# A change to a kernel

A Trainium2 kernel in raw Bass. Each change is traced through the code before it is run; then its result is given, and at the end why.

## The inputs

From the reference program:

~~~python
D_MODEL = 1024
BATCH = 1
SEQ = 256
DEPTH = 1
N_META = 16
BLOCK = 128
WINDOW = 128
ATTN_PAD = BLOCK - N_META
ATTN_WIDTH = D_MODEL // 2
HEAD_DIM = 64
N_Q_HEADS = ATTN_WIDTH // HEAD_DIM
N_KV_HEADS = 2
GQA = N_Q_HEADS // N_KV_HEADS
KV_WIDTH = N_KV_HEADS * HEAD_DIM
SSM_WIDTH = D_MODEL - ATTN_WIDTH
SSM_CH = 16
SSM_GROUPS = SSM_WIDTH // SSM_CH
SSM_STATE = 64
DT_MIN = 0.001
DT_MAX = 0.1
IN_WIDTH = ATTN_WIDTH + 2 * KV_WIDTH + SSM_WIDTH
PEER_HEADS = 8
PEER_N_KEYS = 128
PEER_EXPERTS = PEER_N_KEYS * PEER_N_KEYS
PEER_TOPK = 16
PEER_DK = 256
PEER_HALF = PEER_DK // 2
PEER_CHUNK = 256
NORM_EPS = 1e-6
MASK_VALUE = -1e30
DEPTH_2 = 2
A_HEADS = D_MODEL // (2 * HEAD_DIM)
B_HEADS = D_MODEL // (4 * HEAD_DIM)
C_HEADS = D_MODEL // (2 * HEAD_DIM)
D_HEADS = D_MODEL // (2 * HEAD_DIM)
D_KV_HEADS = D_HEADS // 4
A_W = A_HEADS * HEAD_DIM
B_W = B_HEADS * 2 * HEAD_DIM
C_W = C_HEADS * HEAD_DIM
D_W = D_HEADS * HEAD_DIM
D_KV_W = D_KV_HEADS * HEAD_DIM
MOBA_TOPK = 3
def setup_inputs(seed=0):
    out = dict(first_inputs(seed))
    for name, value in second_inputs(seed + 1).items():
        if name != "x":
            out[name + "_2"] = value
    return out
def setup_inputs(seed=0):
    import zlib
    import numpy as np
    out = dict(_drawn_inputs(seed))
    spreads = {}
    factors = {'q_norm_g': 3.518,
     'k_norm_g': 3.047,
     'attn_sinks': 38.056,
     'ssm_a_re': 8.0,
     'ssm_glu_b': 5.324,
     'attn_out_g': 3.241,
     'ssm_out_g': 3.164,
     'norm2_g': 3.062,
     'qkn_e_2': 6.618,
     'lam_e_2': 3.998,
     'subln_e_2': 4.211,
     'ln_o_2': 3.708,
     'qkn_o_2': 8.0,
     'phi_pe_2': 7.138}
    for name, (base, spread) in spreads.items():
        noise = np.random.default_rng([zlib.crc32(name.encode()), seed]).standard_normal(out[name].shape)
        drawn = base * np.exp(spread * noise) if base else spread * noise
        out[name] = jnp.asarray(drawn.astype(out[name].dtype))
    for name, factor in factors.items():
        out[name] = (out[name] * factor).astype(out[name].dtype)
    return out
~~~

## The kernel

This version passes the check below. Parts that the changes do not touch are left out, as marked.

~~~python
from contextlib import ExitStack
import numpy as np
import concourse.bass as bass
from concourse import mybir
ALU = mybir.AluOpType
ACT = mybir.ActivationFunctionType
AX = mybir.AxisListType
F32 = mybir.dt.float32
U32 = mybir.dt.uint32
P = 128
D = 1024
KT = D // P
SEQ = 256
QT = SEQ // P
META = 16
TOK = META + SEQ
DH = 64
# ... lines 18 to 23 left out
SG = 32
SC = 16
SN = 64
ST = SG * SN // P
SPAN = META + P
PH = 8
NKEY = 128
TOPK = 16
TWO_PI = 2.0 * np.pi
TWO_PI_HI = 6.28125
TWO_PI_LO = TWO_PI - TWO_PI_HI
ROUND = 12582912.0
COLS = {}
# ... lines 37 to 49 stand in the diff
NROWS = _n
TILE = [("glu_w", 0, 512), ("w_out", 0, 512), ("w_out", 512, 512)]
TILE += [("w_query", c, CHUNK) for c in range(0, 2048, CHUNK)]
LOADS = [("w_in", 768, 512), ("w_in", 512, 256), ("w_in", 0, 512)] + QT * TILE
# ... lines 54 to 60 left out
class Weights:
# ... lines 62 to 65 left out
        self.next = 0
        self.done_with = {}
    def free(self, i, sem, value):
        self.done_with[i] = (sem, value)
# ... lines 70 to 79 left out
    def wait(self, pe, i):
        pe.wait_ge(self.loaded[i % RING], 16 * (i // RING + 1))
    def at(self, i, k, a, b):
        return self.ring[:, i % RING, k, a:b]
class Signal:
    def __init__(self, sem):
        self.sem, self.total = sem, 0
class Span:
    def __init__(self, signal):
        self.of, self.base = signal, signal.total
    def add(self, n=1):
        self.of.total += n
        return self.of.sem, n
    def at(self, n):
        return self.of.sem, self.base + n
class Chain:
    def __init__(self, eng, sem):
        self.eng, self.sem, self.n = eng, sem, 0
    def step(self, ins):
        self.mark(ins)
        self.wait()
    def mark(self, ins):
        self.n += 1
        ins.then_inc(*self.sem.add())
    def wait(self, behind=0):
        if self.n > behind:
            self.eng.wait_ge(*self.sem.at(self.n - behind))
def bc(ap, n):
    return ap.unsqueeze(2).to_broadcast([ap.shape[0], ap.shape[1], n])
def bm(ap, n):
    return ap.unsqueeze(1).to_broadcast([ap.shape[0], n, ap.shape[1]])
class Room:
    def __init__(self, nc, at, end):
        self.nc, self.start, self.at, self.end = nc, at, at, end
# ... lines 114 to 119 left out
class Tensors:
# ... lines 121 to 123 left out
    def sem(self, name):
        if name not in self.signals:
            self.signals[name] = Signal(self.core.enter_context(self.nc.semaphore(name)))
        return Span(self.signals[name])
    def col(self, name):
        return self.cols[:, slice(*COLS[name])]
    def row(self, name):
        return self.rows[:, slice(*ROWS[name])]
class Stage:
# ... lines 133 to 136 left out
    def sem(self, name):
        return self.t.sem(name)
    def __enter__(self):
        self.mark = self.t.room.at
        return self
    def __exit__(self, *a):
        self.t.room.at = self.mark
# ... lines 144 to 148 left out
def beside(main, other, per):
    owed = 0.0
    for _ in main:
        owed += per
        while owed >= 1.0:
            next(other, None)
            owed -= 1.0
        yield
def one_by_one(*stages):
    for stage in stages:
        yield from stage()
def paced(*stages):
    for stage, rate in stages:
        lane, owed, live = stage(), 0.0, True
        while live:
            owed += rate
            while owed >= 1.0 and live:
                owed -= 1.0
                live = next(lane, lane) is not lane
            yield
def run(lane):
    for _ in lane:
        pass
def norm1(t, T):
    turned, placed, rooted, normed = (t.sem(x) for x in ("n_turned", "n_placed", "n_rooted", "n_normed"))
    rows, c0 = (META, 0) if T == 2 else (P, META + T * P)
    x = t.xm[:, :] if T == 2 else t.X[:, T, :]
    xn = t.xmn[:, :] if T == 2 else t.HN[:, T, :]
    banks = ((t.PS[0], t.PS[1]), (t.PS[3], t.PS[4]), (t.PS[2],))[T]
    per = KT // len(banks)
    def act():
        t.act.wait_ge(t.constants, 32)
        t.act.wait_ge(t.tokens[T], 16)
        t.ach.step(t.act.activation(xn, x, ACT.Square, accum_out=t.ssq[0:rows, T:T + 1]))
        t.act.activation(t.root[0:rows, T:T + 1], t.ssq[0:rows, T:T + 1], ACT.Sqrt, bias=t.col("eps")[0:rows],
                         scale=1.0 / D).then_inc(*rooted.add())
        yield
        t.act.wait_ge(*normed.at(1))
        t.act.activation(xn, x, ACT.Copy, scale=t.rstd[0:rows, T:T + 1]).then_inc(*normed.add())
        yield
    def pe():
        yield
        t.pe.wait_ge(*normed.at(2))
        for h, bank in enumerate(banks):
            for k in range(per):
                ins = t.pe.transpose(bank[:, k * rows:(k + 1) * rows], xn[:, (per * h + k) * P:(per * h + k + 1) * P],
                                     t.ident[0:rows, 0:rows])
            ins.then_inc(*turned.add())
        yield
    def dve():
        t.dve.wait_ge(*rooted.at(1))
        t.dve.reciprocal(t.rstd[0:rows, T:T + 1], t.root[0:rows, T:T + 1]).then_inc(*normed.add())
        yield
        yield
        for h, bank in enumerate(banks):
            t.dve.wait_ge(*turned.at(h + 1))
            t.dve.tensor_tensor(t.XT[:, per * h:per * h + per, c0:c0 + rows],
                                bank[:, 0:per * rows].rearrange("p (k m) -> p k m", k=per),
                                bc(t.col("norm1")[:, per * h:per * h + per], rows), ALU.mult).then_inc(*placed.add())
        t.placed1[T] = placed.at(len(banks))
        yield
# ... lines 210 to 216 stand in the diff
        t.w.wait(t.pe, 0)
        for a in range(4):
# ... lines 219 to 233 stand in the diff
    c0 = META + T * P
# ... lines 235 to 250 stand in the diff
        yield
# ... lines 252 to 271 stand in the diff
        t.qkv_ready[T] = copied.at(n)
        yield
    return steps(pe(), act())
def head_norm1(t, T):
    squared, rooted, normed, turned, placed = (
        t.sem(x) for x in ("h_squared", "h_rooted", "h_normed", "h_turned", "h_placed"))
# ... lines 278 to 294 left out
    def dve():
# ... lines 296 to 306 left out
        t.dch.wait()
        t.dve.tensor_tensor(hd(t.qx[:, :]), hd(t.qn[:, T, :]), bc(t.hrs[:, 0:8], DH), ALU.mult).then_inc(*normed.add())
# ... lines 309 to 327 left out
        t.heads_ready[T] = placed.at(3 if T == 0 else 2)
        yield
    def pe():
# ... lines 331 to 337 stand in the diff
        for a in range(4):
            ins = t.pe.transpose(t.PS[2][:, a * P:(a + 1) * P], t.qx[:, a * P:(a + 1) * P], t.ident[:, :])
        ins.then_inc(*turned.add())
# ... lines 341 to 351 left out
def attention1(t, T):
    scored, least, expd, sunk, turned, placed, mixed, written = (
        t.sem(x) for x in ("a_scored", "a_least", "a_expd", "a_sunk", "a_turned", "a_placed", "a_mixed", "a_written"))
# ... lines 355 to 361 left out
    def pe():
        t.pe.wait_ge(*t.heads_ready[T])
        t.pe.wait_ge(*t.qkv_ready[1])
        def scores(h):
# ... lines 366 to 373 left out
            ins.then_inc(*scored.add())
# ... lines 375 to 402 left out
    def dve():
        if T == 0:
            t.dve.wait_ge(t.late, 32)
            t.dch.step(t.dve.tensor_scalar(t.nsink[:, :], t.row("sinks"), -1.0, None, ALU.mult))
        yield
        for i in range(NU + 5):
            if i < NU:
                t.dve.wait_ge(*scored.at(i + 1))
# ... lines 411 to 414 left out
            if i == NU:
                t.dve.wait_ge(*least.at(NU))
                t.dve.tensor_tensor(t.adsk[:, :], t.amn[:, :], t.nsink[:, :], ALU.subtract).then_inc(*sunk.add())
# ... lines 418 to 427 left out
    def act():
        for i in range(NU + 5):
            if 4 <= i <= NU + 3:
# ... lines 431 to 437 left out
                t.act.activation(t.apt[0:META, h % 2, n, :], t.PS[2][0:META, n * P:(n + 1) * P],
                                 ACT.Copy).then_inc(*placed.add())
# ... lines 440 to 451 left out
def mix_attention(t, T):
    rooted, turned, placed, summed, added = (
        t.sem(x) for x in ("m_rooted", "m_turned", "m_placed", "m_summed", "m_added"))
    f = load_of("w_out", T)
    banks = (t.PS[3], t.PS[2])
    def pe():
        t.pe.wait_ge(*t.attn_ready[T])
        t.pe.wait_ge(*t.heads_ready[1])
        for a in range(4):
            ins = t.pe.transpose(t.PS[2][:, a * P:(a + 1) * P], t.attn[T][:, a * P:(a + 1) * P], t.ident[:, :])
        ins.then_inc(*turned.add())
        yield
        yield
        for c in range(2):
            t.pe.wait_ge(*placed.at(1))
            t.w.wait(t.pe, f + c)
            for k in range(4):
                ins = t.pe.matmul(banks[c][:, :], t.mT[:, k, :], t.w.at(f + c, k, 0, 512), start=k == 0, stop=k == 3)
            ins.then_inc(*summed.add())
            yield
    def act():
        t.act.wait_ge(*t.attn_ready[T])
        t.ach.step(t.act.activation(t.zs[:, :, :].rearrange("p a m -> p (a m)"), t.attn[T][:, :], ACT.Square,
                                    accum_out=t.ssq[:, 3:4]))
        t.act.activation(t.root[:, 3:4], t.ssq[:, 3:4], ACT.Sqrt, bias=t.col("eps"),
                         scale=1.0 / 512).then_inc(*rooted.add())
        yield
    def dve():
        yield
        t.dve.wait_ge(*turned.at(1))
        t.dve.tensor_tensor(t.mT[:, :, :], t.PS[2][:, :].rearrange("p (a m) -> p a m", a=4),
                            bc(t.col("mix")[:, 0:4], P), ALU.mult).then_inc(*placed.add())
        t.dve.wait_ge(*rooted.at(1))
        t.dch.step(t.dve.reciprocal(t.rstd[:, 3:4], t.root[:, 3:4]))
        yield
        yield
        for c in range(2):
            t.dve.wait_ge(*summed.at(c + 1))
            t.dve.scalar_tensor_tensor(t.X[:, T, c * 512:(c + 1) * 512], banks[c][:, :], t.rstd[:, 3:4],
                                       t.X[:, T, c * 512:(c + 1) * 512], ALU.mult, ALU.add).then_inc(*added.add())
# ... lines 492 to 508 stand in the diff
                         scale=-6.283185).then_inc(*sines.add())
        t.sines = sines.at(2)
        yield
    def dve():
        ch = t.dch
        t.dve.wait_ge(*dts.at(1))
        ch.step(t.dve.tensor_tensor(th, li, dt_, ALU.mult))
        t.dve.tensor_tensor(u1, lr, dt_, ALU.mult).then_inc(*turns.add())
        ch.step(t.dve.tensor_scalar(kk, th, 1.0 / TWO_PI, ROUND, ALU.mult, ALU.add))
        ch.step(t.dve.tensor_scalar(kk, kk, ROUND, None, ALU.subtract))
# ... lines 519 to 530 stand in the diff
        ch.step(t.dve.tensor_tensor(nr, mag, COS[:, :, 1], ALU.mult))
        ch.step(t.dve.tensor_scalar(nr, nr, 1.0, None, ALU.subtract))
        ch.mark(t.dve.tensor_tensor(ni, mag, SIN[:, :, 1], ALU.mult))
# ... lines 534 to 537 left out
        for o, a, b, op in ((cfr, nr, ni, ALU.add), (cfi, ni, nr, ALU.subtract)):
            ch.mark(t.dve.tensor_tensor(u1, a, lr, ALU.mult))
# ... lines 540 to 559 left out
def ssm(t, T):
    W = SPAN if T == 0 else P
    c0 = 0 if T == 0 else SPAN
    off = W - P
# ... lines 564 to 566 left out
    driven, rotated, scanned, back, read, kept, geld, gated, sigd, closed = (
        t.sem(x) for x in ("s_driven", "s_rotated", "s_scanned", "s_back", "s_read", "s_kept", "s_geld",
                           "s_gated", "s_sigd", "s_closed"))
    COS, SIN, rT = t.COS, t.SIN, t.r2
# ... lines 571 to 582 stand in the diff
                ins = t.pe.matmul(drive_b[j % 2][:, x * W:(x + 1) * W], b[r:r + 32, j // 4, :],
                                  t.uT[r:r + 32, j // 4, c0:c0 + W], start=True, stop=True)
            ins.then_inc(*driven.add())
        def out(j):
            a, r = divmod(j, 4)
            if j == 0:
                t.pe.wait_ge(*t.folded)
            if r == 0:
                if a >= 2:
                    t.pe.wait_ge(*geld.at(a - 1))
                t.pe.matmul(y[a], t.diagd[:, a, :], t.uT[:, a, c0 + off:c0 + W], start=a < 2, stop=False,
# ... lines 594 to 599 left out
        def gates(a):
            t.pe.wait_ge(*geld.at(a + 1))
            if a == 0:
                t.w.wait(t.pe, g)
            for o in range(4):
# ... lines 605 to 613 stand in the diff
            yield
            if j >= 8 and j % 4 == 0:
                gates(j // 4 - 2)
            yield
        gates(3)
        t.w.free(g, *gated.at(4))
        yield
    def dve():
        t.dve.wait_ge(*t.sines)
        if T == 1:
            t.dve.wait_ge(*t.state_ready)
            t.dve.wait_ge(*t.scores_ready[0])
        def rotate(j):
# ... lines 627 to 629 left out
            t.dve.tensor_tensor(b4, p, bm(SIN[:, j, 0:W], 2), ALU.mult).then_inc(*rotated.add())
        def scan(j):
            m = t.mag[:, j:j + 1].to_broadcast([P, W])
            if j >= 2 and T == 0:
                t.dve.wait_ge(*kept.at(j - 1))
            for x in range(2):
                start = 0.0 if T == 0 else t.state[:, x, j:j + 1]
                ins = t.dve.tensor_tensor_scan(rT[:, j % 2, x, 0:W], m, v2[:, x, :], start, ALU.mult, ALU.add)
                t.dch.mark(ins) if x == 0 else ins.then_inc(*scanned.add())
        def add(j):
            t.dch.wait()
            t.dve.wait_ge(*rotated.at(j + 1))
            t.dve.wait_ge(*scanned.at(j))
            t.dch.mark(t.dve.tensor_tensor(v2[:, 0, :], a4[:, 0, :], b4[:, 1, :], ALU.add))
            t.dch.mark(t.dve.tensor_tensor(v2[:, 1, :], a4[:, 1, :], b4[:, 0, :], ALU.subtract))
# ... lines 645 to 652 left out
        for j in range(ST + 1):
# ... lines 654 to 663 left out
            t.dch.wait()
            yield
        for _ in range(4):
# ... lines 667 to 675 left out
    def pool():
        if T == 1:
            return
        for j in range(ST + 1):
            yield
            if j >= 1:
                t.pool.wait_ge(*scanned.at(j))
                t.pool.tensor_copy(t.last[:, :, j - 1], rT[:, (j - 1) % 2, :, W - 1]).then_inc(*kept.add())
# ... lines 684 to 687 left out
        t.pool.wait_ge(*kept.at(ST))
        for o, a, b in ((0, lr, sc), (1, li, ss), (2, lr, ss), (3, li, sc)):
            t.pch.mark(t.pool.tensor_tensor(t.st4[:, o, :], a, b, ALU.mult))
        t.pch.wait()
        t.pool.tensor_tensor(t.state[:, 0, :], t.st4[:, 0, :], t.st4[:, 1, :], ALU.subtract).then_inc(*kept.add())
        t.pool.tensor_tensor(t.state[:, 1, :], t.st4[:, 2, :], t.st4[:, 3, :], ALU.add).then_inc(*kept.add())
# ... lines 694 to 711 left out
def close_mixer(t, T):
    squared, summed, rooted, added, turned, placed, normed = (
        t.sem(x) for x in ("c_squared", "c_summed", "c_rooted", "c_added", "c_turned", "c_placed", "c_normed"))
    f = load_of("w_out", T)
    one = t.col("one")
    def pe():
        t.pe.wait_ge(*t.mixed_ready[T])
        for c in range(2):
            t.w.wait(t.pe, f + c)
# ... lines 721 to 723 left out
            ins.then_inc(*summed.add())
# ... lines 725 to 738 left out
    def act():
# ... lines 740 to 749 left out
        t.act.activation(t.root[:, 5:6], t.ssq[:, 5:6], ACT.Sqrt, bias=t.col("eps"),
                         scale=1.0 / D).then_inc(*rooted.add())
        yield
    def dve():
# ... lines 754 to 757 left out
        for c in range(2):
            t.dve.wait_ge(*summed.at(c + 1))
# ... lines 760 to 763 left out
        for h in range(2):
            t.dve.wait_ge(*turned.at(h + 1))
            t.dve.tensor_tensor(t.xt[:, 4 * h:4 * h + 4, :], t.PS[6 + h][:, :].rearrange("p (k m) -> p k m", k=4),
                                bc(t.col("norm2")[:, 4 * h:4 * h + 4], P), ALU.mult).then_inc(*placed.add())
# ... lines 768 to 773 left out
        t.dve.scalar_tensor_tensor(t.HN[:, T, :], t.X[:, T, :], t.rstd[:, 5 + T:6 + T], t.row("norm2"), ALU.mult,
                                   ALU.mult).then_inc(*normed.add())
        t.rstd_ready[T], t.tokens_normed[T] = normed.at(1), normed.at(2)
# ... lines 777 to 851 stand in the diff
    def __init__(self, t, room, rows, slots):
        NI = self.NI
        self.t, self.rows, self.slots = t, rows, slots
        self.v, self.fi, self.sc, self.cf, self.e = (
            room.sb(f"peer_{x}", [P, 2, TOPK]) for x in ("v", "fi", "sc", "cf", "e"))
        self.iu, self.cab = (room.sb(f"peer_{x}", [P, 2, TOPK], U32) for x in ("iu", "cab"))
        self.cu, self.ef = room.sb("peer_cu", [P, TOPK], U32), room.sb("peer_ef", [P, TOPK])
        self.nm, self.den, self.rden = (room.sb(f"peer_{x}", [P, NI]) for x in ("nm", "den", "rden"))
        self.ex, self.dots, self.A = (room.sb(f"peer_{x}", [P, NI, TOPK]) for x in ("ex", "dots", "A"))
        self.idx = room.sb("peer_idx", [P, NI, TOPK], U32)
        self.diag = room.sb("peer_diag", [P, self.RD, P])
        self.pairs = room.sb("peer_pairs", [P, 2, TOPK, TOPK])
        self.expd, self.dotted, self.geld, self.acted, self.diagd, self.spent, self.total = (
            t.sem(x) for x in ("expd", "dotted", "geld", "acted", "diagd", "spent", "total"))
        self.chosen = t.chosen = t.sem("chosen")
        self.landed = [t.sem(f"rows_landed{i}") for i in range(slots)]
    def slot(self, n):
        return self.rows[:, n % self.slots, :]
    def top16(self, vals, inds, x, rest):
        ch, dve = self.t.dch, self.t.dve
        ch.step(dve.max(vals[:, 0:8], x))
        ch.mark(dve.max_index(inds[:, 0:8], vals[:, 0:8], x))
        ch.step(dve.match_replace(rest, vals[:, 0:8], x, -3.0e38))
        ch.step(dve.max(vals[:, 8:16], rest))
        ch.step(dve.max_index(inds[:, 8:16], vals[:, 8:16], rest))
# ... lines 877 to 883 stand in the diff
        ch, dve = self.t.dch, self.t.dve
        ch.mark(dve.tensor_copy(self.fi[:, :, :], self.iu[:, :, :]))
        cand = self.pairs[:, 0]
        ch.step(dve.tensor_tensor(cand, bc(self.v[:, 0, :], TOPK), bm(self.v[:, 1, :], TOPK), ALU.add))
        if it >= 2:
            dve.wait_ge(*self.expd.at(it - 1))
        self.top16(self.sc[:, it % 2, :], self.cu[:, :], cand.rearrange("p a b -> p (a b)"),
                   self.pairs[:, 1].rearrange("p a b -> p (a b)"))
    def expert_numbers(self, it):
        t, ch, dve = self.t, self.t.dch, self.t.dve
        ch.mark(dve.tensor_scalar(self.nm[:, it:it + 1], self.sc[:, it % 2, 0:1], -1.0, None, ALU.mult))
# ... lines 895 to 898 left out
            ch.mark(dve.tensor_tensor(self.pairs[:, side], bc(self.cf[:, side, :], TOPK), bm(t.row("iota16"), TOPK),
                                      ALU.is_equal))
        ch.wait()
# ... lines 902 to 904 left out
        ch.wait()
# ... lines 906 to 908 left out
        dve.tensor_copy(self.idx[:, it, :], self.ef[:, :]).then_inc(*self.chosen.add())
        dve.wait_ge(*self.chosen.at(it + 1))
    def choose(self, it, part):
        if part < 2:
            self.best_keys(it, part)
        elif part == 2:
            self.best_pairs(it)
        else:
            self.expert_numbers(it)
    def scale(self, m):
        it, k = divmod(self.G * m, TOPK)
        dve = self.t.dve
        if k == 0:
            dve.wait_ge(*self.expd.at(it + 1))
            self.t.dch.step(dve.reciprocal(self.rden[:, it:it + 1], self.den[:, it:it + 1]))
        dve.wait_ge(*self.geld.at(m + 1))
        dve.scalar_tensor_tensor(self.A[:, it, k:k + self.G], self.A[:, it, k:k + self.G], self.rden[:, it:it + 1],
                                 self.ex[:, it, k:k + self.G], ALU.mult, ALU.mult).then_inc(*self.acted.add())
    def finish(self, T):
        t = self.t
        t.dve.wait_ge(*self.spent.at((T + 1) * PH * TOPK))
# ... lines 930 to 932 left out
    def vector(self):
        t = self.t
        N = self.NI * TOPK
        for n in range(N + 1):
            it, k = divmod(n, TOPK)
            if n < N:
                t.dve.wait_ge(*self.landed[n % self.slots].at(16 * (n // self.slots + 1)))
                u = self.slot(n)[:, 0:D]
                t.dve.tensor_tensor_reduce(u, u, t.HN[:, it // PH, :], 1.0, 0.0, ALU.mult, ALU.add,
# ... lines 942 to 949 stand in the diff
        self.finish(1)
        yield
    def weigh(self, it):
        act = self.t.act
        act.wait_ge(*self.chosen.at(it + 1))
        act.activation(self.ex[:, it, :], self.sc[:, it % 2, :], ACT.Exp, bias=self.nm[:, it:it + 1],
                       accum_out=self.den[:, it:it + 1]).then_inc(*self.expd.add())
    def scalar(self):
        t = self.t
# ... lines 959 to 965 stand in the diff
                t.act.wait_ge(*self.acted.at(m + 1))
                for d in range(self.G * m, self.G * m + self.G):
                    if d >= self.RD:
                        t.act.wait_ge(*self.spent.at(d - self.RD + 1))
                    t.act.activation(self.diag[:, d % self.RD, :], t.ident[:, :], ACT.Copy,
                                     scale=self.A[:, d // TOPK, d % TOPK:d % TOPK + 1]).then_inc(*self.diagd.add())
            if n < N and n % self.G == self.G - 1:
                i, j = divmod(n - self.G + 1, TOPK)
# ... lines 974 to 990 left out
    def gathers(self):
        t = self.t
        for it in range(self.NI):
            t.pool.wait_ge(*self.chosen.at(it + 1))
# ... lines 995 to 1002 left out
        for it in range(2):
# ... lines 1004 to 1008 left out
def norm_transpose(nc, core, name, t, src, gain, groups, weights, meta=None, first=None):
    G = max(groups, 1)
# ... lines 1011 to 1015 left out
    with Stage(t, name) as s:
# ... lines 1017 to 1021 left out
        summed, mean, root, normed, turned, placed, vchain, achain = (
            s.sem(x) for x in ("summed", "mean", "root", "normed", "turned", "placed", "vchain", "achain"))
        with nc.Block(no_gpsimd_drain=True) as block:
# ... lines 1025 to 1028 left out
            def _(act):
                if groups:
                    ch = Chain(act, achain)
                    for a, rows, _, i in parts:
# ... lines 1033 to 1037 left out
                        act.sem_inc(*summed.add())
# ... lines 1039 to 1042 left out
            def _(dve):
                ch = Chain(dve, vchain)
                def place(n):
                    a, rows, c0, i = parts[n]
                    for h in range(2):
                        dve.wait_ge(*turned.at(2 * n + h + 1))
                        b = (2 * n + h) % 4
                        o = t.XT[:, 4 * h:4 * h + 4, c0:c0 + rows]
                        ps = t.PS[b][:, :].rearrange("p (k m) -> p k m", k=4)[:, :, 0:rows]
                        if gain is None:
                            dve.tensor_copy(o, ps).then_inc(*placed.add())
                        else:
                            dve.tensor_tensor(o, ps, bc(t.col(gain)[:, 4 * h:4 * h + 4], rows),
                                              ALU.mult).then_inc(*placed.add())
                for n, (a, rows, _, i) in enumerate(parts):
                    if groups:
                        dve.wait_ge(*summed.at(n + 1))
# ... lines 1060 to 1086 left out
class HeadNorms:
    def __init__(self, s, groups):
        self.groups = groups
        self.offs = [0]
        for a, _ in groups:
# ... lines 1092 to 1094 left out
        self.squared, self.mean, self.root = s.sem("h_squared"), s.sem("h_mean"), s.sem("h_root")
        self.steps = s.sem("h_steps")
# ... lines 1097 to 1112 left out
        ch = self.chain
# ... lines 1114 to 1125 left out
def project(nc, core, name, t, jobs, weights, loads=(), ahead=None, norms=(), spans=None):
    with Stage(t, name) as s:
        summed, out_v, out_a, landed = (s.sem(x) for x in ("summed", "out_v", "out_a", "landed"))
# ... lines 1129 to 1132 left out
        def copied(eng, i):
# ... lines 1134 to 1137 left out
        with nc.Block(no_gpsimd_drain=True) as block:
            @block.tensor
            def _(pe):
                for i, (pairs, rows, width, _, _, chunk, last) in enumerate(jobs):
                    if chunk is not None:
                        weights.wait(pe, chunk)
# ... lines 1144 to 1148 left out
                    ins.then_inc(*summed.add())
# ... lines 1150 to 1159 left out
            def _(dve):
                if ahead_v is not None:
                    ahead_v(dve)
                for i, (_, rows, width, dst, kind, _, _) in enumerate(jobs):
                    if on_v[i]:
                        dve.wait_ge(*summed.at(i + 1))
# ... lines 1166 to 1173 left out
            def _(act):
                if ahead_a is not None:
                    ahead_a(act)
                for i, (_, rows, width, dst, kind, _, _) in enumerate(jobs):
                    if not on_v[i]:
                        act.wait_ge(*summed.at(i + 1))
                        act.activation(dst, t.PS[i % 6][0:rows, 0:width], ACT.Copy).then_inc(*out_a.add())
# ... lines 1181 to 1191 left out
def head_norm(nc, core, name, t, parts, weights, ready=()):
    with Stage(t, name) as s:
# ... lines 1194 to 1200 left out
        squared, mean, root, normed, turned, placed, vchain = (
            s.sem(x) for x in ("squared", "mean", "root", "normed", "turned", "placed", "vchain"))
# ... lines 1203 to 1208 left out
        with nc.Block(no_gpsimd_drain=True) as block:
# ... lines 1210 to 1227 left out
            def _(dve):
# ... lines 1229 to 1253 left out
                def place(n):
                    rows = parts[n][0].shape[0]
                    for heads, gain, scaled, dst in parts[n][1]:
                        i = count["turned"]
                        dve.wait_ge(*turned.at(i + 1))
                        dve.tensor_scalar(dst, t.PS[i % 6][:, 0:rows], gain, -0.125 if scaled else 1.0, ALU.mult,
                                          ALU.mult).then_inc(*placed.add())
                        count["turned"] += 1
# ... lines 1262 to 1282 left out
def attention(nc, core, name, t, units, outs, weights, bias, sinks=None, twice=None):
    NU = len(units)
    R = 3
    with Stage(t, name) as s:
# ... lines 1287 to 1295 left out
        scored, least, expd, sunk, counted, turned, placed, mixed, written, vch = (
            s.sem(x) for x in ("scored", "least", "expd", "sunk", "counted", "turned", "placed", "mixed",
                               "written", "vch"))
# ... lines 1299 to 1305 left out
        with nc.Block(no_gpsimd_drain=True) as block:
# ... lines 1307 to 1310 left out
            def _(pe):
                def scores(i):
                    q, keys = units[i][0], units[i][1]
# ... lines 1314 to 1320 left out
                    ins.then_inc(*scored.add())
# ... lines 1322 to 1348 left out
            def _(dve):
                ch = Chain(dve, vch)
                def low(i):
                    _, keys, bcols, _, _ = units[i]
                    w = sum(k.shape[1] for k, _ in keys)
                    dve.wait_ge(*scored.at(i + 1))
# ... lines 1355 to 1366 left out
                def put(i):
                    keys = units[i][1]
# ... lines 1369 to 1372 left out
                    part = [n for n, (k, _) in enumerate(keys) if k.shape[1] < P]
# ... lines 1374 to 1383 left out
                def out(o):
# ... lines 1385 to 1398 left out
                    dve.tensor_tensor(dst, ps, bc(rden[:, a:b], w), ALU.mult).then_inc(*written.add())
# ... lines 1400 to 1422 left out
def even_gates(nc, core, t, pj, o3, weights):
    with Stage(t, "egate") as s:
# ... lines 1425 to 1429 left out
        sgz, lams, lexp, vch, squared, mean, root = (
            s.sem(x) for x in ("sgz", "lams", "lexp", "vch", "squared", "mean", "root"))
        with nc.Block(no_gpsimd_drain=True) as block:
# ... lines 1433 to 1446 left out
            def _(dve):
                ch = Chain(dve, vch)
                lam = t.row("lam").rearrange("p (a b d) -> p a b d", a=2, b=2)
# ... lines 1450 to 1464 left out
                ch.step(dve.tensor_tensor(ob[:, :, :], ob[:, :, :], bm(t.row("subln"), QT * 4), ALU.mult))
# ... lines 1466 to 1470 left out
def odd_gates(nc, core, t, pj, branches, weights):
    with Stage(t, "ogate") as s:
# ... lines 1473 to 1475 left out
        opened, vch = s.sem("opened"), s.sem("vch")
# ... lines 1477 to 1501 left out
def compress(nc, core, t, pj, ck, weights):
    NC = 15
    with Stage(t, "cmp") as s:
# ... lines 1505 to 1511 left out
        loaded, doubled, turned, placed, hidden, pcopied, active, done, vch = (
            s.sem(x) for x in ("loaded", "doubled", "turned", "placed", "hidden", "pcopied", "active", "done",
# ... lines 1514 to 1577 left out
def first_block(t, dram):
    t.constants, t.late, t.ssm_in, t.keys_in = (
        t.core.enter_context(t.nc.semaphore(x)) for x in ("constants_in", "late_in", "ssm_in", "keys_in"))
    t.tokens = [t.core.enter_context(t.nc.semaphore(f"tokens_in{i}")) for i in range(3)]
    t.dch, t.ach, t.pch = (Chain(e, t.sem(x)) for e, x in ((t.dve, "dve_chain"), (t.act, "act_chain"),
                                                           (t.pool, "pool_chain")))
    t.placed1, t.qkv_ready, t.heads_ready, t.attn_ready, t.half_added = ({} for _ in range(5))
    t.mixed_ready, t.x_turned, t.rstd_ready, t.tokens_normed, t.scores_ready = ({} for _ in range(5))
    t.head_scored = [t.sem(f"head_scored{T}") for T in range(QT)]
    area = t.area
    t.COS, t.SIN = (area.sb(x, [P, ST, SPAN + 1]) for x in ("cos", "sin"))
# ... lines 1589 to 1595 left out
    t.qs, t.qT = over.sb("qs", [P, 512]), over.sb("qT", [P, 4, P])
    start = area.at
    t.g4 = area.sb("g4", [P, 2, 4, P])
    t.xt = Room(t.nc, start, area.at).sb("xt", [P, KT, P])
# ... lines 1600 to 1604 left out
    t.S = area.sb("S", [P, 2 * PH, NKEY])
    t.HN = area.sb("HN", [P, QT, D])
    start = area.at
    t.keys = area.sb("keys", [P, 2 * PH, NKEY])
# ... lines 1609 to 1628 left out
    t.nsink, t.amn, t.adsk, t.aden, t.arden = (over.sb(x, [P, PH]) for x in ("nsink", "amn", "adsk", "aden", "arden"))
    t.attn = [over.sb("attn0", [P, 512]), attn1]
    print("over", over.end-over.at)
    for a, n in ((t.ident[:, :], "ident"), (t.cols[:, :], "cols")):
        t.act.dma_start(a, dram[n]).then_inc(t.constants, 16)
    for a, n in ((t.rows[:, :], "rows"), (t.window[:, :], "window")):
        t.act.dma_start(a, dram[n]).then_inc(t.late, 16)
    for a, n in ((t.br, "b_re"), (t.bi, "b_im"), (t.cr, "c_re"), (t.ci, "c_im")):
        t.act.dma_start(a[:, :, :], dram[n]).then_inc(t.ssm_in, 16)
    t.sp.dma_start(t.X[:, 0, :], dram["x"][0:P, :]).then_inc(t.tokens[0], 16)
    t.sp.dma_start(t.xm[:, :], dram["meta_tokens"]).then_inc(t.tokens[2], 16)
# ... lines 1640 to 1658 stand in the diff
    t.w.pump(t.sp)
    run(query(t, 0))
# ... lines 1661 to 1671 stand in the diff
            for a, m in ((t.bias[:, :, :], "alibi"), (t.count[:, :], "count"), (t.cbias[:, :, :, :], "cbias")):
                t.sp.dma_start(a, dram[m]).then_inc(bias_in, 16)
        t.w.pump(t.sp)
# ... lines 1675 to 1677 left out
def second_block(nc, core, t, dram, out, w):
# ... lines 1679 to 1684 left out
    def causal(Qt, Kt, Vs, vcol, width, of_out, cols_of, kv=None, vw=DH):
        units = []
# ... lines 1687 to 1724 left out
    with Stage(t, "od") as s1:
# ... lines 1726 to 1738 left out
        with Stage(t, "od2") as s2:
            QD = s2.sb("QD", [P, 4, SEQ])
# ... lines 1741 to 1758 left out
            units = [(QD[DH * (h % 2):DH * (h % 2) + DH, h // 2, q * P:(q + 1) * P],
# ... lines 1760 to 1777 left out
        t.PS = [core.enter_context(nc.psum_tensor(f"bank{i}", [P, 512], F32)) for i in range(8)]
# ... lines 1779 to 1789 left out
def constants():
# ... lines 1791 to 1803 left out
def layout(i):
# ... lines 1805 to 1807 left out
    def col(name, a):
        cols[:, slice(*COLS[name])] = a
    tiles = lambda a: np.asarray(a).reshape(-1, P).T
    col("norm1", tiles(i["norm1_g"][0]))
    col("mix", tiles(np.concatenate([i["attn_out_g"][0], i["ssm_out_g"][0]])))
    col("ln_e", tiles(i["ln_e_2"][0]))
    col("ln_o", tiles(i["ln_o_2"][0]))
    col("norm2", tiles(i["norm2_g"][0]))
    twice = lambda a: np.concatenate([a, a], -1).T
# ... lines 1817 to 1819 left out
    col("qkn_o", twice(i["qkn_o_2"][0]))
    col("lr", i["ssm_a_re"][0].reshape(ST, P).T)
    col("li", i["ssm_a_im"][0].reshape(ST, P).T)
# ... lines 1823 to 1835 stand in the diff
    for g in range(SG):
        j, h = divmod(g, 2)
        for n in bpad:
# ... lines 1839 to 1864 left out
~~~

## The check

Each version is built for the chip and then run in the instruction-level simulator with its race detector on. The run must end, and the outputs must be finite and agree with the reference within bounds. A version can fail by a data race, a semaphore race, a deadlock, NaN or inf, wrong values, a read of memory that it has not written, or a refusal by the build. The simulator fills memory that was never written with NaN and refuses most reads of bytes that still belong to an earlier tile. The race detector takes semaphore waits and drains, with what follows from them, as order. Queue order serves between TensorE's matmuls and transposes, except in the row-tile case below; on another engine it does not order a compute instruction's write after an earlier compute instruction's read, whatever the distance. It also counts as data races, when nothing orders them, two engines on one PSUM bank and 32-partition quadrant, reads included; two matmuls from different row tiles of one tiling mode into one bank and quadrant; and two Pool instructions in which different Q7 cores both read or both write the same 16 partitions, the cores being counted from each operand's start partition. A wait on an engine's compute instruction covers its earlier compute instructions. Most reads of SBUF or PSUM bytes last written under another tensor's name are refused, padding included.

## Change 1, to the kernel above

~~~diff
--- before.py
+++ after.py
@@ -37,13 +37,14 @@
 _n = 0
 for _name, _w in (("norm1", KT), ("mix", KT), ("ln_e", KT), ("ln_o", KT), ("norm2", KT), ("qn", 1), ("kn", 1),
                   ("qkn_e", 4), ("qkn_o", 6), ("lr", ST), ("li", ST), ("logdt", ST), ("ssm_d", 4),
-                  ("glu_b", 4), ("cmp_row", 1), ("halfpi", 1), ("eps", 1), ("one", 1)):
+                  ("glu_b", 4), ("cmp_row", 1), ("halfpi", 1), ("eps", 1), ("one", 1),
+                  ("time", SPAN + 1)):
     COLS[_name] = (_n, _n + _w)
     _n += _w
 NCOLS = _n
 ROWS = {}
 _n = 0
-for _name, _w in (("norm2", D), ("subln", 2 * DH), ("sinks", 8), ("lam", 4 * DH), ("time", SPAN + 1),
+for _name, _w in (("norm2", D), ("subln", 2 * DH), ("sinks", 8), ("lam", 4 * DH),
                   ("iota16", 16)):
     ROWS[_name] = (_n, _n + _w)
     _n += _w
@@ -210,7 +211,8 @@
     return steps(act(), dve(), pe())
 def project_u(t):
     summed, copied = t.sem("u_summed"), t.sem("u_copied")
-    banks = (t.PS[5], t.PS[6], t.PS[7], t.PS[2])
+    banks = (t.PS[5], t.PS[0], t.PS[1], t.PS[2])
+    t.u_ready = copied
     def pe():
         for T in range(3):
             t.pe.wait_ge(*t.placed1[T])
@@ -219,15 +221,18 @@
             for k in range(KT):
                 ins = t.pe.matmul(banks[a][:, 0:TOK], t.w.at(0, k, a * P, (a + 1) * P), t.XT[:, k, :], start=k == 0,
                                   stop=k == KT - 1)
+                if k == KT // 2 - 1:
+                    yield
             ins.then_inc(*summed.add())
-            yield
-        t.w.free(0, *summed.at(4))
+            if a == 3:
+                t.w.free(0, *summed.at(4))
+            yield
     def act():
         for a in range(4):
+            yield
             t.act.wait_ge(*summed.at(a + 1))
             t.act.activation(t.uT[:, a, :], banks[a][:, 0:TOK], ACT.Copy).then_inc(*copied.add())
             yield
-        t.u_ready = copied.at(4)
     return steps(pe(), act())
 def project_qkv(t, T):
     summed, copied = t.sem("qkv_summed"), t.sem("qkv_copied")
@@ -235,16 +240,22 @@
     qb = t.PS[3] if T == 0 else t.PS[1]
     def pe():
         t.w.wait(t.pe, 1)
+        t.pe.wait_ge(*t.u_ready.at(4))
         if T == 1:
             t.pe.wait_ge(*t.qkv_ready[0])
         for k in range(KT):
             ins = t.pe.matmul(t.PS[0][:, 0:256], t.XT[:, k, c0:c0 + P], t.w.at(1, k, 0, 256), start=k == 0,
                               stop=k == KT - 1)
+            if k == KT // 2 - 1:
+                yield
         ins.then_inc(*summed.add())
         if T == 0:
+            yield
             for k in range(KT):
                 ins = t.pe.matmul(t.PS[1][0:META, 0:256], t.XT[:, k, 0:META], t.w.at(1, k, 0, 256), start=k == 0,
                                   stop=k == KT - 1)
+                if k == KT // 2 - 1:
+                    yield
             ins.then_inc(*summed.add())
         else:
             t.w.free(1, *summed.at(1))
@@ -252,20 +263,24 @@
         t.w.wait(t.pe, 2)
         for k in range(KT):
             ins = t.pe.matmul(qb[:, :], t.XT[:, k, c0:c0 + P], t.w.at(2, k, 0, 512), start=k == 0, stop=k == KT - 1)
-            if k == KT // 2 - 1:
+            if k % 2 and k < KT - 1:
                 yield
         ins.then_inc(*summed.add())
         if T == 1:
             t.w.free(2, *summed.at(2))
         yield
     def act():
+        yield
+        yield
         t.act.wait_ge(*summed.at(1))
         t.act.activation(t.kv[:, T, :], t.PS[0][:, 0:256], ACT.Copy).then_inc(*copied.add())
         if T == 0:
+            yield
+            yield
             t.act.wait_ge(*summed.at(2))
             t.act.activation(t.kvm[:, :], t.PS[1][0:META, 0:256], ACT.Copy).then_inc(*copied.add())
-        yield
-        yield
+        for _ in range(4):
+            yield
         n = 3 if T == 0 else 2
         t.act.wait_ge(*summed.at(n))
         t.act.activation(t.qn[:, T, :], qb[:, :], ACT.Copy).then_inc(*copied.add())
@@ -331,7 +346,7 @@
         yield
         yield
         yield
-        t.pe.wait_ge(*t.u_ready)
+        t.pe.wait_ge(*t.u_ready.at(4))
         t.pe.wait_ge(*normed.at(n + 1))
         if T == 1:
             t.pe.wait_ge(*t.attn_ready[0])
@@ -492,17 +507,18 @@
             yield
         t.half_added[T] = added.at(2)
     return steps(pe(), act(), dve())
-def tables(t):
+def tables(t, W=SPAN + 1):
     lr, li, COS, SIN = t.col("lr"), t.col("li"), t.COS, t.SIN
     dt_, th, mag, nr, ni, den, u1, u2, frac, kk, cfr, cfi = (t.small[:, i, :] for i in range(12))
     t.mag = mag
     dts, turns, sines, folded = (t.sem(x) for x in ("t_dts", "t_turns", "t_sines", "t_folded"))
-    W = SPAN + 1
     def act():
+        t.act.wait_ge(t.constants, 32)
         t.act.activation(dt_, t.col("logdt"), ACT.Exp).then_inc(*dts.add())
         t.act.wait_ge(*turns.at(1))
         t.act.activation(mag, u1, ACT.Exp).then_inc(*dts.add())
-        yield
+        for _ in range(4):
+            yield
         t.act.wait_ge(*turns.at(2))
         t.act.activation(SIN[:, :, :], SIN[:, :, :], ACT.Sin, scale=6.283185).then_inc(*sines.add())
         t.act.activation(COS[:, :, :], COS[:, :, :], ACT.Sin, bias=t.col("halfpi"),
@@ -519,12 +535,18 @@
         ch.step(t.dve.scalar_tensor_tensor(frac, kk, -TWO_PI_HI, th, ALU.mult, ALU.add))
         ch.step(t.dve.scalar_tensor_tensor(frac, kk, -TWO_PI_LO, frac, ALU.mult, ALU.add))
         ch.step(t.dve.tensor_scalar(frac, frac, 1.0 / TWO_PI, None, ALU.mult))
-        t.dve.wait_ge(t.late, 32)
-        ch.step(t.dve.tensor_tensor(SIN[:, :, :], bc(frac, W), bm(t.row("time"), ST), ALU.mult))
-        ch.step(t.dve.tensor_scalar(COS[:, :, :], SIN[:, :, :], ROUND, ROUND, ALU.add, ALU.subtract))
-        ch.step(t.dve.tensor_tensor(SIN[:, :, :], SIN[:, :, :], COS[:, :, :], ALU.subtract))
+        ch.mark(t.dve.tensor_tensor(SIN[:, :, :], bc(frac, W), bm(t.col("time"), ST), ALU.mult))
+        yield
+        ch.wait()
+        ch.mark(t.dve.tensor_scalar(COS[:, :, :], SIN[:, :, :], ROUND, ROUND, ALU.add, ALU.subtract))
+        yield
+        ch.wait()
+        ch.mark(t.dve.tensor_tensor(SIN[:, :, :], SIN[:, :, :], COS[:, :, :], ALU.subtract))
+        yield
+        ch.wait()
         t.dve.scalar_tensor_tensor(COS[:, :, :], SIN[:, :, :], -1.0, SIN[:, :, :], ALU.mult,
                                    ALU.max).then_inc(*turns.add())
+        yield
         yield
         t.dve.wait_ge(*sines.at(2))
         t.dve.wait_ge(*dts.at(2))
@@ -571,12 +593,13 @@
     a4, b4, v2 = t.a4[:, :, 0:W], t.b4[:, :, 0:W], t.v2[:, :, 0:W]
     g = load_of("glu_w", T)
     def pe():
-        t.pe.wait_ge(*t.u_ready)
         t.pe.wait_ge(t.ssm_in, 64)
         if T == 1:
             t.pe.wait_ge(*t.scores_ready[0])
         def drive(j):
             r = 32 * (j % 4)
+            if r == 0 and T == 0:
+                t.pe.wait_ge(*t.u_ready.at(j // 4 + 1))
             if j >= 2:
                 t.pe.wait_ge(*rotated.at(j - 1))
             for x, b in ((0, t.br), (1, t.bi)):
@@ -605,9 +628,10 @@
                 ins = t.pe.matmul(gate[o], t.w.at(g, a, o * P, (o + 1) * P), t.zT[:, a, :], start=False, stop=a == 3,
                                   skip_group_check=True)
             ins.then_inc(*gated.add())
+        drive(0)
         for j in range(ST + 2):
-            if j < ST:
-                drive(j)
+            if j + 1 < ST:
+                drive(j + 1)
             yield
             if j >= 2:
                 out(j - 2)
@@ -777,75 +801,96 @@
         yield
     return steps(pe(), act(), dve())
 def query(t, T):
-    queried, qcopied, turned, placed, scored, kept = (
-        t.sem(x) for x in ("q_queried", "q_copied", "q_turned", "q_placed", "q_scored", "q_kept"))
+    queried, qcopied, turned, placed, scored = (
+        t.sem(x) for x in ("q_queried", "q_copied", "q_turned", "q_placed", "q_scored"))
+    kept = t.head_scored[T]
     f = load_of("w_query", T)
-    NC = PH // 2
+    units = [(0, 0, 2), (0, 2, 2)] + [(i, 0, 4) for i in range(1, PH // 2)]
+    NQ = len(units)
     def pe():
         t.pe.wait_ge(*t.x_turned[T])
-        def project(i):
+        def project(u):
+            i, c, n = units[u]
             t.w.wait(t.pe, f + i)
-            if i >= 2:
-                t.pe.wait_ge(*qcopied.at(i - 1))
+            if u >= 2:
+                t.pe.wait_ge(*qcopied.at(u - 1))
             for k in range(KT):
-                ins = t.pe.matmul(t.PS[4 + i % 2][:, :], t.xt[:, k, :], t.w.at(f + i, k, 0, 512), start=k == 0,
-                                  stop=k == KT - 1)
-                if k == KT // 2 - 1:
+                ins = t.pe.matmul(t.PS[4 + u % 2][:, 0:n * P], t.xt[:, k, :], t.w.at(f + i, k, c * P, (c + n) * P),
+                                  start=k == 0, stop=k == KT - 1)
+                if k % n == n - 1 and k < KT - 1:
                     yield
             ins.then_inc(*queried.add())
-            t.w.free(f + i, *queried.at(i + 1))
-            yield
-        def score(i):
-            t.pe.wait_ge(*qcopied.at(i + 1))
-            if i:
-                t.pe.wait_ge(*placed.at(i))
-            for x in range(4):
+            if u >= 1:
+                t.w.free(f + i, *queried.at(u + 1))
+            yield
+        def score(u):
+            i, c, n = units[u]
+            t.pe.wait_ge(*qcopied.at(u + 1))
+            if u:
+                t.pe.wait_ge(*placed.at(u))
+            for x in range(n):
                 ins = t.pe.transpose(t.PS[6][:, x * P:(x + 1) * P], t.qs[:, x * P:(x + 1) * P], t.ident[:, :])
             ins.then_inc(*turned.add())
             yield
-            t.pe.wait_ge(*placed.at(i + 1))
+            t.pe.wait_ge(*placed.at(u + 1))
             t.pe.wait_ge(t.keys_in, 16)
-            if i:
-                t.pe.wait_ge(*kept.at(i))
-            for x in range(4):
-                ins = t.pe.matmul(t.PS[7][:, x * P:(x + 1) * P], t.qT[:, x, :], t.keys[:, 4 * i + x, :], start=True,
-                                  stop=True)
+            if u:
+                t.pe.wait_ge(*kept.at(u))
+            for x in range(n):
+                ins = t.pe.matmul(t.PS[7][:, x * P:(x + 1) * P], t.qT[:, x, :], t.keys[:, 4 * i + c + x, :],
+                                  start=True, stop=True)
             ins.then_inc(*scored.add())
             yield
         yield from project(0)
         yield from score(0)
         yield from project(1)
-        for i in range(1, NC):
-            if i + 1 < NC:
-                yield from project(i + 1)
-            yield from score(i)
+        for u in range(1, NQ):
+            if u + 1 < NQ:
+                yield from project(u + 1)
+            yield from score(u)
     def act():
         t.act.wait_ge(*t.rstd_ready[T])
         t.act.wait_ge(*t.state_ready)
-        yield
-        yield
-        for i in range(NC):
-            t.act.wait_ge(*queried.at(i + 1))
-            if i:
-                t.act.wait_ge(*turned.at(i))
-            t.act.activation(t.qs[:, :], t.PS[4 + i % 2][:, :], ACT.Copy,
+        def copy(u):
+            i, c, n = units[u]
+            t.act.wait_ge(*queried.at(u + 1))
+            if u:
+                t.act.wait_ge(*turned.at(u))
+            t.act.activation(t.qs[:, 0:n * P], t.PS[4 + u % 2][:, 0:n * P], ACT.Copy,
                              scale=t.rstd[:, 5 + T:6 + T]).then_inc(*qcopied.add())
-            yield
-            yield
-            t.act.wait_ge(*turned.at(i + 1))
-            if i:
-                t.act.wait_ge(*scored.at(i))
-            t.act.activation(t.qT[:, :, :], t.PS[6][:, :].rearrange("p (x m) -> p x m", x=4),
+        def place(u):
+            i, c, n = units[u]
+            t.act.wait_ge(*turned.at(u + 1))
+            if u:
+                t.act.wait_ge(*scored.at(u))
+            t.act.activation(t.qT[:, 0:n, :], t.PS[6][:, 0:n * P].rearrange("p (x m) -> p x m", x=n),
                              ACT.Copy).then_inc(*placed.add())
-            yield
-            t.act.wait_ge(*scored.at(i + 1))
+        def keep(u):
+            i, c, n = units[u]
+            t.act.wait_ge(*scored.at(u + 1))
             if T == 1:
-                t.act.wait_ge(*t.chosen.at(2 * i + 2))
-            t.act.activation(t.S[:, 4 * i:4 * i + 4, :], t.PS[7][:, :].rearrange("p (x m) -> p x m", x=4),
-                             ACT.Copy).then_inc(*kept.add())
-            t.head_scored[T] = kept
-            yield
-        t.scores_ready[T] = kept.at(NC)
+                t.act.wait_ge(*t.chosen.at((4 * i + c + n) // 2))
+            t.act.activation(t.S[:, 4 * i + c:4 * i + c + n, :],
+                             t.PS[7][:, 0:n * P].rearrange("p (x m) -> p x m", x=n), ACT.Copy).then_inc(*kept.add())
+        def wait_for(u):
+            for _ in range(KT // units[u][2]):
+                yield
+        yield from wait_for(0)
+        copy(0)
+        place(0)
+        yield
+        keep(0)
+        yield
+        yield from wait_for(1)
+        for u in range(1, NQ):
+            copy(u)
+            if u + 1 < NQ:
+                yield from wait_for(u + 1)
+            place(u)
+            yield
+            keep(u)
+            yield
+        t.scores_ready[T] = kept.at(NQ)
     return steps(pe(), act())
 class Peer:
     NI, RD, G = QT * PH, 3, 2
@@ -877,7 +922,7 @@
     def best_keys(self, it, side):
         t = self.t
         T, h = divmod(it, PH)
-        t.dve.wait_ge(*t.head_scored[T].at(h // 2 + 1))
+        t.dve.wait_ge(*t.head_scored[T].at(h + 1 if h < 2 else h // 2 + 2))
         rest = self.pairs[:, 1].rearrange("p a b -> p (a b)")[:, 0:NKEY]
         self.top16(self.v[:, side, :], self.iu[:, side, :], t.S[:, 2 * h + side, :], rest)
     def best_pairs(self, it):
@@ -942,8 +987,9 @@
                                            self.dots[:, it, k:k + 1]).then_inc(*self.dotted.add())
             if n and n % self.G == 0:
                 self.scale(n // self.G - 1)
-            if k % 4 == 2 and it + 2 < self.NI:
-                self.choose(it + 2, k // 4)
+            ahead, part = divmod(n - 6, TOPK)
+            if part % 4 == 0 and 2 <= ahead + 2 < self.NI:
+                self.choose(ahead + 2, part // 4)
             if n == PH * TOPK + 8:
                 self.finish(0)
             yield
@@ -959,7 +1005,7 @@
         N = self.NI * TOPK
         for n in range(N + 1):
             it, k = divmod(n, TOPK)
-            if k == 0 and it + 1 < self.NI:
+            if k == 6 and it + 1 < self.NI:
                 self.weigh(it + 1)
             if n and n % self.G == 0:
                 m = n // self.G - 1
@@ -1640,19 +1686,19 @@
     t.sp.dma_start(t.X[:, 1, :], dram["x"][P:SEQ, :]).then_inc(t.tokens[1], 16)
     t.w.pump(t.sp)
     table = tables(t)
-    run(norm1(t, 0))
-    run(norm1(t, 2))
     next(table)
-    run(norm1(t, 1))
-    next(table)
-    front = one_by_one(lambda: project_u(t), lambda: project_qkv(t, 0))
-    run(beside(table, front, 3))
-    run(front)
+    run(beside(one_by_one(lambda: norm1(t, 0), lambda: norm1(t, 2)), table, 0.5))
+    run(beside(norm1(t, 1), table, 0.5))
+    inputs = project_u(t)
+    for _ in range(3):
+        next(inputs)
+    mixer = one_by_one(lambda: inputs, lambda: project_qkv(t, 0), lambda: project_qkv(t, 1),
+                       lambda: head_norm1(t, 0), lambda: attention1(t, 0), lambda: head_norm1(t, 1),
+                       lambda: mix_attention(t, 0), lambda: attention1(t, 1))
+    run(beside(table, mixer, 1))
     t.sp.wait_ge(*t.folded)
     t.sp.dma_start(t.keys[:, :, :], dram["keys"]).then_inc(t.keys_in, 16)
-    mixer = one_by_one(lambda: project_qkv(t, 1), lambda: head_norm1(t, 0), lambda: attention1(t, 0), lambda: head_norm1(t, 1),
-                       lambda: mix_attention(t, 0), lambda: attention1(t, 1))
-    run(beside(ssm(t, 0), mixer, 1.05))
+    run(beside(ssm(t, 0), mixer, 1.2))
     run(mixer)
     t.w.pump(t.sp)
     run(close_mixer(t, 0))
@@ -1661,11 +1707,12 @@
     run(peer.begin())
     t.w.pump(t.sp)
     peer.gathers()
-    rest = paced((lambda: mix_attention(t, 1), 1.0), (lambda: ssm(t, 1), 0.85), (lambda: close_mixer(t, 1), 0.7),
+    rest = paced((lambda: mix_attention(t, 1), 1.0), (lambda: ssm(t, 1), 1.0), (lambda: close_mixer(t, 1), 1.0),
                  (lambda: query(t, 1), 0.7))
     bias_in = t.core.enter_context(t.nc.semaphore("bias_in"))
     for n, _ in enumerate(steps(peer.vector(), peer.scalar(), peer.tensor())):
-        next(rest, None)
+        if n >= 6:
+            next(rest, None)
         if n == 140:
             assert 1 in t.scores_ready
             t.sp.wait_ge(*t.mixed_ready[1])
@@ -1823,13 +1870,14 @@
     col("logdt", np.repeat(i["ssm_log_dt"][0], SN).reshape(ST, P).T)
     col("ssm_d", tiles(i["ssm_d"][0]))
     col("glu_b", tiles(i["ssm_glu_b"][0]))
+    col("time", np.arange(SPAN + 1, dtype=f))
     col("eps", f(EPS))
     col("one", f(1))
     col("cmp_row", (np.arange(P) >= 31).astype(f)[:, None])
     col("halfpi", f(np.pi / 2))
     for name, a in (("norm2", i["norm2_g"][0]), ("subln", i["subln_e_2"][0]), ("sinks", i["attn_sinks"][0]),
                     ("lam", i["lam_e_2"][0].reshape(-1)),
-                    ("time", np.arange(SPAN + 1)), ("iota16", np.arange(16))):
+                    ("iota16", np.arange(16))):
         rows[slice(*ROWS[name])] = a
     bpad = {n: np.zeros((P, 4, P), f) for n in ("b_re", "b_im")}
     cpad = {n: np.zeros((P, ST, 2 * SC), f) for n in ("c_re", "c_im")}
~~~

### Trace

1. Hunks in order.
   - "time" (145 columns) moves from ROWS to COLS.
   - project_u: banks 5,0,1,2, half-chunk yields, `t.u_ready = copied`.
   - project_qkv: a `u_ready.at(4)` wait, more yields.
   - head_norm1: `.at(4)`.
   - tables: a constants wait, the late wait gone, steps split into marks and yields.
   - ssm: u_ready per quarter, drive one trip ahead.
   - query: five units over PS4/5/6/7, a semaphore per T.
   - Peer: best_keys counts, choose shifted by 6, weigh at k == 6.
   - Driver: new interleaving and rates, rest from n = 6.
   - layout: the "time" column.

2. "time". `bm(t.col("time"), ST)` is [P,16,145], equal to `bc(frac, W)`. The layout writes arange(145) into those columns. cols grows by 580 bytes per partition and rows shrinks by 580. Who orders the read? ACT waits `constants, 32`, then raises dts, and DVE waits `dts.at(1)`. lr, li and logdt are covered the same way.

3. The removed `wait_ge(t.late, 32)`. Rows and window still need it. attention1 has its own `t.dve.wait_ge(t.late, 32)` for T == 0 before nsink, and later DVE readers (norm2, iota16) follow it. Whether PE reads the window in scores is in lines left out; nothing printed shows it.

4. tables rounds. DVE: R1 marks SIN, R2 waits and marks COS, R3 SIN, R4 COS with turns 2, R5 yields, R6 waits `sines.at(2)`. ACT: R1 to R4 end in the four yields, and R5 waits `turns.at(2)` and runs both Sins. Each `ch.wait()` covers the previous mark, whatever other chain marks come between. Could norm1 interleaved at 0.5 block? ACT's R1 needs only turns 1, which DVE's R1 gives. norm1's waits name instructions emitted in the same or an earlier round. No printed part of tables runs on PE, so there PE itself waits only for norm1's semaphores. No cycle.

5. project_u banks. PS0 and PS1 were last read by norm1(0)'s DVE, and PE waits `placed1[T]` for all three T. PS2 is covered by placed1[2]. Rounds: PE finishes chunk a in round 2a+2, ACT copies it in that round, and the free comes in round 8. Three `next(inputs)` emit one copy. The accumulation left half done in PS0 stays intact if other groups use other banks; a first_mm clears only its own bank. Which banks drive_b and y name is left out.

6. project_qkv. PE rewrites PS0 and PS1 that ACT copies for u; `t.pe.wait_ge(*t.u_ready.at(4))` closes that. For T = 0 PE increments in R2, R4 and R8; ACT waits 1, 2, 3 in R3, R5, R9. For T = 1, increments in R2 and R6, waits in R3 and R7. qb = PS1 at T = 1 is protected by `qkv_ready[0]` = 3. PS3 was read by norm1(1), covered by placed1[1].

7. ssm. `t.u_ready` is a Span assigned when project_u is called, so the printed `.at` uses are valid. Drive(0) waits 1, drive(4) waits 2, drive(8) 3, drive(12) 4. Drive(4) is emitted in ssm round 10; the mixer is then past project_u round 4, where copy 2 is emitted. `out(4a)` reads uT chunk a after drive(4a)'s wait on the same queue. Drive(j+1) waits `rotated.at(j)`, so rotate(j-1), the last reader of that parity bank, is done. That wait also separates drives from different row tiles in one bank. Does it now block `out(j-2)` that DVE needs first? rotate(j-1) needs driven(j), already issued; the middle of DVE's loop is left out, but out(j-2) consumes scan results later than that rotate's input. At j = 15 there is no drive(16).

8. query units: rows 0-1, 2-3, 4-7, 8-11, 12-15; weight columns c*P and keys 4i+c+x agree. Head h lies in rows 2h and 2h+1, so the counts are 1, 2, 3, 3, 4, 4, 5, 5; `h + 1 if h < 2 else h // 2 + 2` gives these. The chosen waits for overwriting S are (4i+c+n)//2 = 1, 2, 4, 6, 8, enough for the heads stored. The chunk-0 weight is freed at u = 1 with queried 2, after both halves.

9. query handshakes. PE: project(0) R1-4, score(0) R5-6, project(1) R7-10, project(2) R11-12, score(1) R13-14, ending R24. ACT: copy(0) and place(0) R5, keep(0) R6, copy(1) R11, place(1) R13, keep(1) R14, copy(4) and place(4) R23, keep(4) R24. Project(u) waits `qcopied.at(u - 1)`, the reader of the same bank. PS6 waits placed(u), PS7 waits kept(u), qs waits turned(u), qT waits scored(u). Place(0) right behind copy(0) needs PE's transposes, which need only copy(0). Closed.

10. Peer shift. n = 0..5 gives ahead = -1, refused by `2 <= ahead + 2`. n = 6 chooses (2,0); ahead = 13 ends at n = 226. Chosen number it+1 comes at n = 16·it-14, before DVE needs its rows at 16·it. weigh(it+1) at n = 16·it+6 follows its choice at 16·it+2, and scale needs it at 16·it+18. best_pairs(it) waits `expd.at(it - 1)`, emitted two heads earlier, so sc parity is safe.

11. Could ACT's keep(4) for T = 1 be emitted too early? It waits chosen 8, made by DVE at n = 98, and DVE needs ACT's geld up to n = 97. With C calls spent on mix, ssm and close_mixer, keep(4) lands at n = C+40 (24 rounds at 0.7 is 35 calls), so C ≥ 57 is required. mix takes about 6 and ssm's PE lane alone has 55 yields plus the end. close_mixer is mostly left out. The passing kernel needed its keep(3) (round 18, 26 calls) at n ≥ 93, so C_old ≥ 68: 6 + S/0.85 + c/0.7 ≥ 68. With S at least 56, C is at least 62 whatever c is. The bound is met.

12. Could it be too late? DVE at n = 102 waits head_scored[1] 1; keep(0) lands at n = C+14, so C ≤ 88. The passing kernel needed C_old ≤ 90 with slower rates, and the new rates shorten C well below 88. `assert 1 in t.scores_ready` at 140 needs C+41 ≤ 140, which then holds.

13. Forecast. No printed line yields a fault. The riskiest new accesses are project_u and project_qkv on PS0/PS1, closed by `placed1` and `u_ready.at(4)`. The riskiest schedule is step 11, where the estimated count meets its bound. The unseen ssm banks and window readers remain. The version is expected to pass.

Verdict before the run: it passes the check (chance of passing: 75 in 100).

### Result

The version passed the check.

## Why change 1 passed

A near version deadlocked:

~~~text
DeadlockException: Deadlock detected!
simulate(): machine quiescent with 54 timeline(s) still parked — deadlock:
  core 0 I-1707: parked on SemWait { wait: SyncWait { sync_type: semaphore, id: 120, ant_name: Some("spent"), wait_mode: sem_ge_imm, wait_value: Some(15), wait_reg: None }, receive_overhead_ns: 8 }
  core 0 I-2891: parked on SemWait { wait: SyncWait { sync_type: semaphore, id: 122, ant_name: Some("chosen"), wait_mode: sem_ge_imm, wait_value: Some(3), wait_reg: None }, receive_overhead_ns: 8 }
[cut]
~~~

From that version to this one:

~~~diff
--- before.py
+++ after.py
@@ -1006,5 +1006,5 @@
         for n in range(N + 1):
             it, k = divmod(n, TOPK)
-            if k == 0 and it + 1 < self.NI:
+            if k == 6 and it + 1 < self.NI:
                 self.weigh(it + 1)
             if n and n % self.G == 0:
~~~

The easiest place to break was the order of `weigh` against `choose`. DVE now takes part 3 of a head's choice at n = 6 + 12 = 18 for head 2, in general n = 16·it+2 for head it+1. This version calls `weigh(it + 1)` at `if k == 6`, n = 16·it+6, four trips later.

The near version keeps `k == 0`. At n = 16 ACT then waits `self.chosen.at(it + 1)` with value 3. DVE raises it at n = 18, but that trip's `self.scale(n // self.G - 1)` comes first and waits `geld.at(9)`. ACT issues that gelu step only after its n = 16 work. So ACT waits for DVE and DVE for ACT.

The message fits: `"chosen"` parked at 3 is likely ACT's `weigh(2)`. `"spent"` at 15 is likely the Pool gathers awaiting a slot (their lines are left out). The fifteenth spent needs diag d = 14, which ACT writes at n = 16, after the blocked `weigh`.

The rule comes from the code: each engine runs its stream in order, so a wait must not precede work that its own producer needs. The message confirms that the run parks.

At the other end, `scale` needs head it+1's `expd` at n = 16·it+18, twelve trips after `weigh`.

On a chip. No chip run of this version is shown, and a pass in the simulator leaves that open.

The trace in hindsight. The forecast was right. Step 10 decided it: "weigh(it+1) at n = 16·it+6 follows its choice at 16·it+2". Recounted, this holds, as does the need at 16·it+18. It did not spell out that k == 0 closes a cycle through geld.

Step 11's c comes from left-out lines, but ssm's printed PE lane alone makes S at least 56, so 6 + 56 = 62 is already above 57, and "The bound is met" follows. The pass settles that the emission order works. Steps 3 and 7 also leaned on left-out lines (readers of the window, ssm banks, the middle of DVE's loop); the pass settles those for the simulator. Step 1's "choose shifted by 6" names the offset in `n - 6`; against the old `k % 4 == 2` each part comes four trips later. Step 13 named bank reuse and the schedule of step 11 as riskiest, while the near run's break was in the schedule of step 10.

To carry over. When a change moves the trip at which one engine produces a value in interleaved streams, recompute the consumer's trip, and check that its wait does not stand before work that the producer needs first.
